# A change to a kernel

A Trainium2 kernel in raw Bass. Each change is traced through the code before it is run; then its result is given, and at the end why.

## The inputs

From the reference program:

~~~python
D_MODEL = 1024
BATCH = 1
SEQ = 512
DEPTH = 2
N_A_LAYERS = DEPTH // 2
N_B_LAYERS = DEPTH - N_A_LAYERS
CONV_WIDTH = 3
D_FF = 2816
N_HEADS = 8
QK_NOPE_DIM = 128
QK_ROPE_DIM = 64
V_HEAD_DIM = 128
Q_LORA_RANK = 512
KV_LORA_RANK = 256
ROPE_THETA = 10000.0
RMS_EPS = 1e-6
Q_BLOCK = 128
DEPTH_2 = 1
HEAD_DIM = 64
A_GROUPS = 4
A_WIDTH = A_GROUPS * HEAD_DIM
CHUNK = 128
B_HEADS = 6
B_WIDTH = B_HEADS * HEAD_DIM
DIL_PAIRS = ((128, 1), (512, 4), (2048, 16))
C_HEADS_PER_GROUP = 2
C_GROUPS = len(DIL_PAIRS)
C_HEADS = C_GROUPS * C_HEADS_PER_GROUP
C_WIDTH = C_HEADS * HEAD_DIM
C_DILATIONS = tuple(d for (w, d) in DIL_PAIRS for _ in range(C_HEADS_PER_GROUP))
N_OFFSETS = DIL_PAIRS[0][0] // DIL_PAIRS[0][1] + 1
MIX_WIDTH = A_WIDTH + B_WIDTH + C_WIDTH
IN_WIDTH = 2 * A_WIDTH + 3 * B_WIDTH + 3 * C_WIDTH
EPS = 1e-6
N_MOD = 6
_drawn_inputs = setup_inputs
def setup_inputs(seed=0):
    out = dict(first_inputs(seed))
    for name, value in second_inputs(seed + 1).items():
        if name != "x":
            out[name + "_2"] = value
    return out
def setup_inputs(seed=0):
    import zlib
    import numpy as np
    out = dict(_drawn_inputs(seed))
    spreads = {}
    factors = {'b_mix_norm': 8.0,
     'b_q_norm': 8.0,
     'kv_in_norm': 8.0,
     'kv_norm': 8.0,
     'ffn_norm': 2.939,
     'g_sgu_2': 5.374,
     'conv_b_2': 4.281,
     'b_sp_2': 2.811}
    for name, (base, spread) in spreads.items():
        noise = np.random.default_rng([zlib.crc32(name.encode()), seed]).standard_normal(out[name].shape)
        drawn = base * np.exp(spread * noise) if base else spread * noise
        out[name] = __import__('jax').numpy.asarray(drawn.astype(out[name].dtype))
    for name, factor in factors.items():
        out[name] = (out[name] * factor).astype(out[name].dtype)
    return out
~~~

## The kernel

This version passes the check below. Parts that the changes do not touch are left out, as marked.

~~~python
from contextlib import ExitStack
import numpy as np
import concourse.bass as bass
from concourse import mybir
F32 = mybir.dt.float32
F32R = mybir.dt.float32r
I32 = mybir.dt.int32
BF16 = mybir.dt.bfloat16
ACT = mybir.ActivationFunctionType
ALU = mybir.AluOpType
AX_X = mybir.AxisListType.X
P = 128
D = 1024
KD = D // P
S = 512
D_FF = 2816
FF = D_FF // P
HEADS = 8
NOPE, ROPE, VD = 128, 64, 128
Q_LORA, KV_LORA = 512, 256
KQ, KKV = Q_LORA // P, KV_LORA // P
# ... lines 22 to 24 left out
HD = 64
A_W, B_W, C_W = 256, 384, 384
GROUPS = A_W // HD
B_HEADS = B_W // HD
QK_SCALE = HD ** -0.5
# ... lines 30 to 37 left out
def vec_layout():
    at, out = 0, {}
    for name, n in (("a_mix", KD), ("a_conv", CONV * KD), ("b_mix", KD), ("q_norm", KQ), ("kv_in", KD),
                    ("kv_norm", KKV), ("ffn_norm0", KD), ("ffn_norm1", KD), ("ffn_conv0", CONV * 2 * FF),
                    ("ffn_conv1", CONV * 2 * FF), ("final", KD), ("b_ada", 6 * KD), ("g_mix", KD),
                    ("g_ffn", KD), ("ffn_conv2", CONV * 2 * FF), ("conv_b", 2 * FF), ("g_final", KD),
                    ("b_sp", GROUPS), ("inv_freq", 1), ("sin_sign", 1)):
        out[name] = (at, n)
        at += n
    out["width"] = at
# ... lines 48 to 54 stand in the diff
    out["width"] = at
    return out
PHASES = (
    ("A_CH", 16, [1]), ("A_B", 8, [1]), ("A_OUT", 8, [1]),
    ("UP0", 2 * FF, [1]), ("DN0", 24, [0, 0, 1]),
    ("DKV", 3, [1]), ("DQ", 4, [1]), ("UKV", 4, [4]), ("UQ", 6, [2]), ("WO", 8, [1]),
# ... lines 61 to 75 left out
def build(nc, w_tiles, ada_tiles, c_in, x_in, vec_in, const_in, rope_in, mask1_in, mask2_in, gsgu_in, wsp_in, pos_in, out):
    T0, M0, DONE_T, DONE_M = schedule()
# ... lines 78 to 81 left out
    with ctx:
# ... lines 83 to 86 left out
        X = sb("X", [P, KD, S])
# ... lines 88 to 94 left out
        cos_t = sb("cos_t", [P, S])
        sin_t = sb("sin_t", [P, S])
        rb = sb("rb", [P, S])
# ... lines 98 to 100 left out
        AT = sb("AT", [P, 2, S])
        RA = sb("RA", [P, S])
        RB = sb("RB", [P, S])
# ... lines 104 to 121 left out
        CG = sb("CG", [P, S], F32, st)
        CU = sb("CU", [P, S], F32, st)
# ... lines 124 to 131 left out
        KR = sb("KR", [P, S], F32, st)
        QN = sb("QN", [P, HEADS, S], F32, st)
        QR = sb("QR", [P, HEADS // 2, S], F32, st)
# ... lines 135 to 145 left out
        FT = sb("FT", [P, 12, S], F32, st)
# ... lines 147 to 175 left out
        ps = [ctx.enter_context(nc.psum_tensor(f"ps{i}", [P, S], F32)) for i in range(8)]
        MIXED = (ps[7], ps[4])
        s_in = {n: sem(f"s_in_{n}") for n in ("x0", "x1", "x2", "x3", "c", "vec", "const", "rope", "gsgu", "wsp", "mask", "pos")}
# ... lines 179 to 182 left out
        s_ev = sem("s_ev")
# ... lines 184 to 201 left out
        s_dve = sem("s_dve")
# ... lines 203 to 211 left out
        s_aux = sem("s_aux")
        s_auxev = sem("s_auxev")
# ... lines 214 to 229 left out
        s_trig = sem("s_trig")
# ... lines 231 to 260 left out
        def cc(name):
            return cst[:, C[name][0]:C[name][0] + C[name][1]]
        def at(t, i):
            return t[:, i, :] if isinstance(i, int) else t[:, bass.ds(i, 1), :].rearrange("p a b -> p (a b)")
        def f32(ap):
            return ap.bitcast(F32)
        ADA_AT = ((0, 1), (2,), (3, 4), (5,))
        NORM_CHUNKS = [KD, KD, KD, KKV, KQ, KD, KD, KD, KD]
        N_A, N_F0, N_KV, N_LK, N_LQ, N_F1, N_FIN, N_F2, N_END = range(9)
# ... lines 270 to 279 stand in the diff
            if i < 2 * B_HEADS:
                STEPS_B.append((i // 4 * 2, 3 - i % 4))
            if i >= 2:
                STEPS_B.append(((i - 2) // 4 * 2 + 1, 3 - (i - 2) % 4))
        BLOCKS_B = len(STEPS_B)
# ... lines 285 to 288 left out
        class Chain:
# ... lines 290 to 296 left out
            def step(self, ins):
                ins.then_inc(self.s, 1)
                self.n += 1
            def wait(self):
                self.eng.wait_ge(self.s, self.n if self.i is None else self.i * self.per + self.n)
            def link(self, ins):
                self.step(ins)
                self.wait()
# ... lines 305 to 352 left out
        def _(pool):
# ... lines 354 to 362 left out
            pool.wait_ge(s_in["wsp"], 16)
# ... lines 364 to 372 left out
        def _(act):
            ch = Chain(act, s_act)
            act.dma_start(vec[:, :], vec_in).then_inc(s_in["vec"], 16)
            for m in range(4):
                act.dma_start(X[:, 2 * m:2 * m + 2, :], x_in[:, 2 * m:2 * m + 2, :]).then_inc(s_in[f"x{m}"], 16)
            act.dma_start(crow[:, :], c_in).then_inc(s_in["c"], 16)
            act.dma_start(cst[:, :], const_in).then_inc(s_in["const"], 16)
            act.dma_start(cos_t[:, :], rope_in[0]).then_inc(s_in["rope"], 16)
            act.dma_start(sin_t[:, :], rope_in[1]).then_inc(s_in["rope"], 16)
            act.dma_start(gsgu[:, :], gsgu_in).then_inc(s_in["gsgu"], 16)
# ... lines 383 to 403 left out
            def residual(phase, tiles_per_m, gname, n, second=False):
                per = 4 * tiles_per_m
                def body(i):
                    for k in range(4):
# ... lines 408 to 411 left out
                        act.wait_ge(s_ev, m + (M0[phase] + 1))
# ... lines 413 to 437 left out
            act.wait_ge(s_in["vec"], 16)
            for m in range(KD):
                if m % 2 == 0:
                    act.wait_ge(s_in[f"x{m // 2}"], 16)
                nc.scalar.activation(XH[:, m, :], X[:, m, :], ACT.Copy, scale=vcol("a_mix", m)).then_inc(s_xh, 1)
# ... lines 443 to 448 left out
            act.wait_ge(s_in["c"], 16)
# ... lines 450 to 470 left out
            for m in range(KD):
                nc.scalar.activation(QXH[:, m, :], X[:, m, :], ACT.Copy, scale=vcol("b_mix", m)).then_inc(s_xh, 1)
                if m % 4 == 3:
                    ahead(T0["DKV"] + 1 + m // 4)
            for k in range(KKV):
                act.wait_ge(s_ev, M0["DKV"] + k + 1)
# ... lines 477 to 480 left out
            for m in range(KKV):
                act.wait_ge(s_nb, NB_KV + m + 1)
                nc.scalar.activation(CLH[:, m, :], CL[:, m, :], ACT.Copy, scale=vcol("kv_norm", m)).then_inc(s_lh, 1)
            for k in range(KQ):
                if k > 1:
                    ahead(T0["DQ"] + k)
                act.wait_ge(s_ev, M0["DQ"] + k + 1)
# ... lines 488 to 491 left out
            for m in range(KQ):
                act.wait_ge(s_nb, NB_Q + m + 1)
                nc.scalar.activation(XH[:, m, :], QL[:, m, :], ACT.Copy, scale=vcol("q_norm", m)).then_inc(s_lh, 1)
# ... lines 495 to 501 left out
            for a in range(BLOCKS_A + 1):
# ... lines 503 to 511 left out
                if b >= 0:
                    L = (b % 4 + 1) * P
                    act.wait_ge(s_rs, b + 1)
                    nc.scalar.activation(PB[b % 4][:, 0:L], PB[b % 4][:, 0:L], ACT.Copy,
                                         scale=stat[:, 3, b:b + 1]).then_inc(s_pn, 1)
# ... lines 517 to 523 left out
            act.dma_start(MK1[:, :, :], mask1_in).then_inc(s_in["mask"], 16)
            act.dma_start(MK2[:, :], mask2_in).then_inc(s_in["mask"], 16)
            act.dma_start(WS[:, :, :], wsp_in).then_inc(s_in["wsp"], 16)
            act.dma_start(posi[:, :], pos_in).then_inc(s_in["pos"], 16)
# ... lines 528 to 535 left out
            for k in range(22):
                ahead(T0["IN2"] + k)
                if k == 6:
                    act.wait_ge(s_arg, 1)
                    nc.scalar.activation(sin_t[:, :], RA[:, :], ACT.Sin, scale=vcol("sin_sign", 0)).then_inc(s_trig, 1)
                    act.wait_ge(s_arg, 2)
                    nc.scalar.activation(cos_t[:, :], RB[:, :], ACT.Sin).then_inc(s_trig, 1)
                if k == 7:
                    act.wait_ge(s_auxev, AUX_2 + 4)
# ... lines 545 to 550 left out
            for c in range(A_W // P):
                act.wait_ge(s_aux, AUX_YA + c + 1)
                nc.scalar.activation(XH[:, c, :], ps[5 + (AUX_YA + c) % 2][:, :], ACT.Copy).then_inc(s_y2h, 1)
# ... lines 554 to 605 left out
        def _(dve):
# ... lines 607 to 617 left out
            def inverse(n, dst):
                dve.wait_ge(s_root, n + 1)
                v.reciprocal(dst[:, :], dst[:, :]).then_inc(s_rb, 1)
# ... lines 621 to 625 left out
            def product(M, i=0, per=0):
                dve.wait_ge(s_pe, i * per + DONE_M[M])
            def residual(phase, tiles_per_m, e, gname, n, gate=None, beside=None, second=False):
                per = 4 * tiles_per_m
                def body(i):
                    for k in range(4):
# ... lines 632 to 634 left out
                        if gate is None:
                            ins = v.tensor_tensor(at(X, m), bank, at(X, m), ALU.add)
                        else:
                            g = gm[:, gate, m:m + 1] if isinstance(m, int) else \
                                gm[:, gate, :][:, bass.ds(m, 1)]
                            ins = v.scalar_tensor_tensor(at(X, m), bank, g, at(X, m), ALU.mult, ALU.add)
                        ins.then_inc(s_ev, 1)
# ... lines 642 to 644 left out
                        if second:
                            dve.wait_ge(s_sq2, m + 1)
                            dve.wait_ge(s_acc2, m + 2)
                            v.tensor_tensor(rbl[:, :], rbl[:, :], AT[:, k % 2, :], ALU.add).then_inc(s_acc2, 1)
# ... lines 649 to 655 left out
            def up(f, phase, deferred):
                w = f"ffn_conv{f}"
                zero_pads()
                def body(i):
                    for j in range(2):
                        jj = i * 2 + j
                        for half, (pad, dst) in enumerate(((TG, CG), (TU, CU))):
                            M = M0[phase] + 2 * j + half
                            product(M, i, 4)
                            if deferred:
                                ins = v.tensor_tensor(pad[:, 2:S + 2], ps[M % 4][:, :], rb[:, :], ALU.mult)
                            else:
                                ins = v.tensor_copy(pad[:, 2:S + 2], ps[M % 4][:, :])
                            ins.then_inc(s_ev, 1)
                            dve.wait_ge(s_ev, i * 4 + (M + 1))
                            if half == 0:
                                conv(dst[:, :], pad, w, jj, 2 * FF, lambda ins: ins.then_inc(s_gc, 1))
# ... lines 673 to 675 left out
                        if deferred:
                            ins = v.tensor_tensor(CU[:, :], CU[:, :], CG[:, :], ALU.mult)
                        else:
                            ins = v.scalar_tensor_tensor(CU[:, :], CU[:, :], vcol("conv_b", jj + FF), CG[:, :],
                                                         ALU.add, ALU.mult)
                        ins.then_inc(s_h, 1)
# ... lines 682 to 684 left out
            ch.link(v.memset(acc[:, :], 0.0))
# ... lines 686 to 690 left out
            inverse(N_A, rb)
            def adaln(i, q):
                a = i * 6 + q
                dve.wait_ge(s_ada_in[q], i * 16 + 16)
                dst = mod[:, a:a + 1] if isinstance(a, int) else mod[:, bass.ds(a, 1)]
                w = ada[:, q, :]
                v.scalar_tensor_tensor(w, w, 1.0, crow[:, :], ALU.mult, ALU.mult, accum_out=dst).then_inc(s_ada, 1)
            dve.wait_ge(s_cact, 1)
            def a_ch(i):
                for k in range(2):
                    for half, dst in enumerate((CG, CU)):
                        M = M0["A_CH"] + 2 * k + half
                        product(M, i, 4)
                        v.tensor_tensor(dst[:, :], ps[M % 4][:, :], rb[:, :], ALU.mult).then_inc(s_ev, 1)
                    dve.wait_ge(s_ev, i * 4 + (M + 1))
                    ch.link(v.tensor_tensor(TG[:, 2:S + 2], CG[:, :], CU[:, :], ALU.mult))
                    conv(at(CV, i * 2 + k), TG, "a_conv", i * 2 + k, KD, ch.link)
# ... lines 708 to 710 left out
            def a_b(i):
                for k in range(4):
                    j, M = i * 4 + k, M0["A_B"] + k
                    product(M, i, 4)
                    v.tensor_tensor(CG[:, :], ps[M % 4][:, :], rb[:, :], ALU.mult).then_inc(s_ev, 1)
                    dve.wait_ge(s_ev, i * 4 + (M + 1))
# ... lines 717 to 728 left out
            ch.link(v.tensor_tensor(mod[:, :], mod[:, :], vec[:, b0:b0 + 6 * KD], ALU.add))
            for row, (part, g) in enumerate(((1, "g_mix"), (4, "g_ffn"))):
                ch.step(v.scalar_tensor_tensor(gm[:, row, :], mod[:, part * KD:(part + 1) * KD], 1.0,
                                               vec[:, V[g][0]:V[g][0] + KD], ALU.add, ALU.mult))
            for row, part in ((2, 2), (3, 5)):
                ch.link(v.tensor_scalar(gm[:, row, :], mod[:, part * KD:(part + 1) * KD], 1.0, None, ALU.add))
            ch.link(v.tensor_tensor(gm[:, 0, :], gm[:, 0, :], vec[:, V["final"][0]:V["final"][0] + KD], ALU.mult))
            inverse(N_F0, rb)
# ... lines 737 to 762 stand in the diff
                v.tensor_copy(dst, ps[5 + aux % 2][:, :] if src is None else src(ps[5 + aux % 2]))\
                    .then_inc(s_auxev, 1)
            for m in range(KD):
                lo_half(QXH[:, m, :], QXL[:, m, :], X[:, m, :], vcol("b_mix", m), (s_xh, KD * E_Q + m + 1), s_xl)
            for k in range(KKV):
# ... lines 768 to 781 stand in the diff
                add_square(N_LQ, k, k)
            for t in range(HEADS // 2):
                for g in range(2):
                    h, M = 2 * t + g, M0["UKV"] + 4 * t + 2 * g
                    product(M)
                    v.tensor_copy(KN[:, h, :], ps[M % 4][:, :]).then_inc(s_ev, 1)
                    if t > 0:
                        take(AUX_V + h - 2, VT[:, h - 2, :])
                    to_aux(AUX_V + h, M + 1)
                if t == 0:
                    inverse(N_LQ, rbl)
                    for m in range(KQ):
                        v.tensor_tensor(QL[:, m, :], QL[:, m, :], rbl[:, :], ALU.mult).then_inc(s_nb, 1)
                if t == 1:
# ... lines 796 to 812 stand in the diff
            def head_lo(h):
                dve.wait_ge(s_oh, h + 1)
                v.tensor_tensor(OL[:, h, :], ps[h % 2][:, :], f32(OH[:, h, :]), ALU.subtract).then_inc(s_ol, 1)
            for a in range(BLOCKS_A + 3):
                if a < BLOCKS_A:
                    L = (a % 4 + 1) * P
                    dve.wait_ge(s_s, a + 1)
                    ch.link(v.reduce_max(stat[:, 0, a:a + 1], ps[SB[a % 4]][:, 0:L], AX_X))
# ... lines 821 to 823 left out
                if 0 <= b:
# ... lines 825 to 828 left out
                    v.tensor_copy(AT[:, b % 2, 0:L], ps[6 + b % 2][:, 0:L]).then_inc(s_ptc, 1)
# ... lines 830 to 835 left out
            head_lo(HEADS - 1)
            residual("WO", 1, E_F1, "ffn_norm1", N_F1)
            inverse(N_F1, rb)
# ... lines 839 to 842 left out
            def spread(dst, src):
                v.tensor_tensor(dst[:, :].rearrange("p (n q) -> p n q", n=4),
                                cc("ident").unsqueeze(1).to_broadcast([P, 4, P]),
                                src.unsqueeze(2).to_broadcast([P, 4, P]), ALU.mult).then_inc(s_dg, 1)
            def token_inverse(n):
                dve.wait_ge(s_root, n + 1)
                ch.link(v.reciprocal(nt[:, 4, :], nt[:, 2, :]))
                spread(RA, nt[:, 4, :])
            dve.wait_ge(s_ssum, N_FIN + 2)
            ch.link(v.tensor_scalar(nt[:, 0, :], ps[4][:, 0:4], 1.0 / D, EPS, ALU.mult, ALU.add))
            ch.link(v.reciprocal(nt[:, 0, :], nt[:, 0, :]))
            ch.link(v.tensor_tensor(nt[:, 1, :], ps[4][:, 4:8], nt[:, 0, :], ALU.mult))
            v.tensor_scalar(nt[:, 1, :], nt[:, 1, :], 1.0 / D, EPS, ALU.mult, ALU.add).then_inc(s_ms, 1)
            dve.wait_ge(s_root, N_FIN + 1)
            ch.link(v.reciprocal(nt[:, 4, :], nt[:, 3, :]))
            ch.link(v.tensor_tensor(nt[:, 4, :], nt[:, 4, :], nt[:, 2, :], ALU.mult))
            spread(RA, nt[:, 4, :])
            spread(RB, nt[:, 2, :])
            dve.wait_ge(s_bc, 1)
            def modulated(e, nb0, row, shift, r):
                for m in range(KD + 1):
                    if m < KD:
                        if m >= 2:
                            dve.wait_ge(s_xl, KD * e + m - 1)
                        v.scalar_tensor_tensor(AT[:, m % 2, :], X[:, m, :], gm[:, row, m:m + 1], r[:, :],
                                               ALU.mult, ALU.mult).then_inc(s_nb, 1)
                    if m >= 1:
                        k = m - 1
                        dve.wait_ge(s_xh, KD * e + k + 1)
                        v.scalar_tensor_tensor(XL[:, k, :], AT[:, k % 2, :],
# ... lines 873 to 879 left out
            two_pi = 2.0 * np.pi
# ... lines 881 to 885 left out
            def positions():
                dve.wait_ge(s_in["pos"], 16)
                ch.link(v.tensor_copy(rbl[:, :], posi[:, :]))
                ch.link(v.tensor_scalar(rbl[:, :], rbl[:, :], vcol("inv_freq", 0), None, ALU.mult))
            def angle(dst, quarter):
                ch.link(v.tensor_scalar(acc[:, :], rbl[:, :], 1.0 / two_pi, quarter, ALU.mult, ALU.add))
                ch.link(v.tensor_scalar(acc[:, :], acc[:, :], magic, None, ALU.add))
                ch.link(v.tensor_scalar(acc[:, :], acc[:, :], -magic, None, ALU.add))
                ch.link(v.scalar_tensor_tensor(dst[:, :], acc[:, :], -part1, rbl[:, :], ALU.mult, ALU.add))
                ch.link(v.scalar_tensor_tensor(dst[:, :], acc[:, :], -part2, dst[:, :], ALU.mult, ALU.add))
                ch.link(v.scalar_tensor_tensor(dst[:, :], acc[:, :], -part3, dst[:, :], ALU.mult, ALU.add))
                ch.link(v.tensor_scalar(dst[:, :], dst[:, :], quarter * two_pi, limit, ALU.add, ALU.min))
                v.tensor_scalar(dst[:, :], dst[:, :], -limit, None, ALU.max).then_inc(s_arg, 1)
            def in_tile(k):
# ... lines 900 to 909 stand in the diff
                                    ALU.mult).then_inc(s_ev, 1)
            def blocks(bank):
                return bank[:, :].rearrange("p (n f) -> p n f", n=4)
            def in_take(k):
                aux = AUX_2 + k
                if k < 2:
                    take(aux, VV[:, :, k * P:(k + 1) * P], blocks)
                elif k < 4:
                    take(aux, U[:, :, (k - 2) * P:(k - 1) * P], blocks)
                elif k == 4:
                    take(aux, CV0[:, :, :], blocks)
                elif k < 7:
# ... lines 922 to 931 stand in the diff
                dve.wait_ge(s_gelu, 1)
                ch.link(v.tensor_tensor(VN[:, :, :], VV[:, :, :], VV[:, :, :], ALU.mult))
                v.reduce_sum(vst[:, 0, :], by_group(VN[:, :, :]), AX_X).then_inc(s_vs, 1)
            def v_norm():
                dve.wait_ge(s_vr, 1)
                ch.link(v.reciprocal(vst[:, 2, :], vst[:, 1, :]))
                ch.link(v.tensor_tensor(by_group(VN[:, :, :]), by_group(VV[:, :, :]),
                                        vst[:, 2, :].unsqueeze(2).to_broadcast([P, 4 * GROUPS, HD]), ALU.mult))
                dve.wait_ge(s_in["gsgu"], 16)
# ... lines 941 to 951 left out
            for k in range(22):
# ... lines 953 to 957 left out
                if k == 3:
                    positions()
                    angle(RA, 0.0)
                if k == 5:
                    angle(RB, 0.25)
                    ch.link(v.memset(acc[:, :], 0.0))
# ... lines 964 to 969 left out
            for c in range(A_W // P):
                dve.wait_ge(s_y2h, c + 1)
                v.tensor_tensor(XL[:, c, :], ps[5 + (AUX_YA + c) % 2][:, :], f32(XH[:, c, :]), ALU.subtract)\
# ... lines 973 to 979 left out
            def softplus(b):
# ... lines 981 to 986 left out
                ch.link(v.scalar_tensor_tensor(sp[:, kb * P:S], ZB[b % 6][:, 0:N], 0.0, EB[b % 3][:, 0:N],
                                               ALU.max, ALU.add))
                v.tensor_tensor(sp[:, kb * P:kb * P + P], sp[:, kb * P:kb * P + P], cc("strict"), ALU.mult)\
                    .then_inc(s_sp, 1)
            def exponent(b):
# ... lines 992 to 996 left out
                v.tensor_tensor(Z[:, 0:P], Z[:, 0:P], cc("strict_neg"), ALU.add).then_inc(s_wa, 1)
# ... lines 998 to 1011 left out
            dve.wait_ge(s_in["mask"], 32)
# ... lines 1013 to 1055 left out
        def _(pe):
            mm = nc.tensor.matmul
            def tile_ready(t, i=0, per=0):
                pe.wait_ge(s_lo, i * per + (t + 1))
            def bank_free(M, i=0, per=0):
                if M >= 4:
                    pe.wait_ge(s_ev, i * per + (M - 3))
                elif not isinstance(i, int) or i > 0:
                    pe.wait_ge(s_ev, i * per + (M - 3))
# ... lines 1065 to 1080 left out
            def sum_squares(n):
                pe.wait_ge(s_acc, SQ0[n + 1])
                mm(ps[4][:, :], cc("ones"), acc[:, :], start=True, stop=True).then_inc(s_ssum, 1)
            def token_squares(src, col):
                for n in range(4):
                    last = mm(ps[4][:, col + n:col + n + 1], src[:, n * P:(n + 1) * P], cc("ones")[:, 0:1],
                              start=True, stop=True)
                last.then_inc(s_ssum, 1)
            def spread(count, bank, src):
                pe.wait_ge(s_dg, count)
                mm(bank[:, :], cc("ones"), src[:, :], start=True, stop=True).then_inc(s_bc, 1)
            def a_ch(i):
                start = isinstance(i, int)
                for k in range(4):
                    wide(T0["A_CH"] + k, M0["A_CH"] + k, i, 4, inputs(E_A) if start and k == 0 else None)
                    if start and k == 2:
                        pe.wait_ge(s_in["const"], 16)
                        sum_squares(N_A)
            repeat(pe, 4, a_ch, peel=1)
            def a_b(i):
                for k in range(4):
                    wide(T0["A_B"] + k, M0["A_B"] + k, i, 4)
            repeat(pe, 2, a_b)
            def out_product(phase, src, ready):
                def body(i):
                    for k in range(4):
                        wide(T0[phase] + k, M0[phase] + k, i, 4, ready if k == 0 else None, src)
                repeat(pe, KD // 4, body)
            out_product("A_OUT", (MH, ML), lambda k: pe.wait_ge(s_yl, k + 1))
            def up(f, phase, e, n):
                def body(i):
                    start = isinstance(i, int)
                    for k in range(4):
                        wide(T0[phase] + k, M0[phase] + k, i, 4, inputs(e) if start and k == 0 else None)
                        if start and k == 0 and n is not None:
                            sum_squares(n)
                repeat(pe, FF // 2, body, peel=1)
            def down(f, phase):
                def body(i):
                    for k in range(4):
                        M = M0[phase] + k
# ... lines 1122 to 1126 left out
                            pe.wait_ge(s_hl, FF * f + BLK * j + n)
                            for b in range(n):
                                c = BLK * j + b
                                last = dot(ps[M % 4][:, :], t, b, HH[:, c, :], HL[:, c, :], c == 0, c == FF - 1)
                            last.then_inc(s_pe, 1)
# ... lines 1132 to 1142 stand in the diff
                    pe.wait_ge(s_auxev, aux - 1)
                for n in range(4):
                    src = AT[:, aux % 2, n::4] if strided else AT[:, aux % 2, n * P:(n + 1) * P]
                    last = nc.tensor.transpose(ps[5 + aux % 2][:, n * P:(n + 1) * P], src, cc("ident"))
                last.then_inc(s_aux, 1)
            for k in range(3):
                wide(T0["DKV"] + k, M0["DKV"] + k, before=inputs(E_KV) if k == 0 else None)
                if k == 0:
                    sum_squares(N_KV)
            for k in range(KQ):
# ... lines 1153 to 1159 stand in the diff
                    M = M0["UKV"] + 4 * t + j
                    bank_free(M)
                    for k in range(KKV):
                        if t == 0 and j == 0:
                            pe.wait_ge(s_ll, k + 1)
                        last = dot(ps[M % 4][:, :], T0["UKV"] + t, 2 * j + k, CLH[:, k, :], CLL[:, k, :],
                                   k == 0, k == KKV - 1)
# ... lines 1167 to 1169 left out
                    if t > 0 and j % 2 == 0:
                        h = 2 * (t - 1) + j // 2
                        turn(AUX_V + h, M0["UKV"] + 2 * h + 1)
            for t in range(6):
                tile_ready(T0["UQ"] + t)
                for j in range(2):
                    M = M0["UQ"] + 2 * t + j
                    bank_free(M)
                    for k in range(KQ):
                        if t == 0 and j == 0:
                            pe.wait_ge(s_ll, KKV + k + 1)
                        last = dot(ps[M % 4][:, :], T0["UQ"] + t, KQ * j + k, XH[:, k, :], XL[:, k, :],
                                   k == 0, k == KQ - 1)
                    last.then_inc(s_pe, 1)
# ... lines 1184 to 1192 stand in the diff
            for a in range(BLOCKS_A + 4):
                if a < BLOCKS_A:
                    h, qb = a // 4, a % 4
                    L, half = (qb + 1) * P, h % 2 * HD
                    bank = ps[SB[a % 4]]
                    if a >= 4:
                        pe.wait_ge(s_p, a - 3)
                    mm(bank[:, 0:L], QN[:, h, qb * P:L], KN[:, h, 0:L], start=True, stop=False)
                    mm(bank[:, L - P:L], mask16[:, 0, :], mask16[:, 1, :], start=False, stop=False,
                       skip_group_check=True)
                    mm(bank[:, 0:L], QR[half:half + HD, h // 2, qb * P:L], KR[half:half + HD, 0:L],
                       start=False, stop=True).then_inc(s_s, 1)
                b = a - 2
                if 0 <= b < BLOCKS_A:
# ... lines 1207 to 1209 left out
                    for kb in range(b % 4 + 1):
                        last = nc.tensor.transpose(ps[6 + b % 2][:, kb * P:(kb + 1) * P],
                                                   PB[b % 4][:, kb * P:(kb + 1) * P], cc("ident"))
                    last.then_inc(s_pt, 1)
                b = a - 4
                if 0 <= b:
# ... lines 1216 to 1219 left out
                    for kb in range(qb + 1):
                        last = mm(ps[h % 2][:, qb * P:(qb + 1) * P], VT[:, h, kb * P:(kb + 1) * P],
                                  AT[:, b % 2, kb * P:(kb + 1) * P], start=kb == 0, stop=kb == qb)
                    last.then_inc(s_pv, 1)
            pe.wait_ge(s_ol, HEADS)
# ... lines 1225 to 1230 left out
            token_squares(rbl, 4)
            spread(1, ps[4], RA)
            spread(2, ps[7], RB)
            n_in = 22
            def second_trip(k):
# ... lines 1236 to 1243 stand in the diff
                    second_trip(k - 1)
                if k == 12:
                    pe.wait_ge(s_ws, 1)
                    pe.wait_ge(s_vn, 1)
                    for g in range(GROUPS):
                        last = mm(MIXED[g // 2][:, (g % 2) * 256:(g % 2) * 256 + 256]
# ... lines 1250 to 1253 left out
            for c in range(A_W // P):
                aux = AUX_YA + c
                pe.wait_ge(s_auxev, aux - 1 if c == 0 else AUX_YA)
                for n in range(4):
                    last = nc.tensor.transpose(ps[5 + aux % 2][:, n * P:(n + 1) * P], YA[:, n, c * P:(c + 1) * P],
                                               cc("ident"))
                last.then_inc(s_aux, 1)
            pe.wait_ge(s_ev, M0["IN2"] + n_in)
            for b in range(BLOCKS_B + 5):
                if b < BLOCKS_B:
# ... lines 1264 to 1267 left out
                    mm(ps[Z_BANK[b % 3]][:, 0:N], FT[half:half + HD, 9 + h // 2, kb * P:(kb + 1) * P],
                       FT[half:half + HD, 6 + h // 2, kb * P:S], start=True, stop=True).then_inc(s_z, 1)
                c = b - 3
                if 0 <= c < BLOCKS_B:
# ... lines 1272 to 1274 left out
                    if last_c is not None:
                        pe.wait_ge(s_wa, last_c + 1)
                    mid = (kb + 1) * P
                    if kb < 3:
                        mm(bank[:, mid:S], cc("strict"), SP[:, last_c % 8, mid:S], start=False, stop=True,
                           skip_group_check=True)
                        mm(bank[:, mid:S], cc("tri"), sp[:, mid:S], start=False, stop=True, skip_group_check=True)
                    mm(bank[:, kb * P:mid], cc("tri"), sp[:, kb * P:mid], start=True, stop=True,
                       skip_group_check=True).then_inc(s_r, 1)
                c = b - 5
                if 0 <= c:
# ... lines 1286 to 1290 left out
                    mm(ps[7 - h // 2 % 2][half:half + HD, kb * P:S], BV[:, kb, h * HD:(h + 1) * HD],
                       WT[c % 3][:, 0:S - kb * P], start=kb == 3, stop=True, skip_group_check=True)\
                        .then_inc(s_bo, 1)
            pe.wait_ge(s_qk, 1 + HEADS // 2 + 2 * (C_W // P))
            pe.wait_ge(s_wa, BLOCKS_B)
            for u in range(8 + 3):
                if u < 8:
# ... lines 1298 to 1300 left out
                    mm(ps[u % 2][:, :], FT[half:half + HD, 0, r::4], FT[half:half + HD, 3, :], start=True, stop=True)
                    for g in (1, 2):
                        last = mm(ps[2 + u % 2][:, (g - 1) * P:g * P], FT[half:half + HD, g, r::4],
                                  FT[half:half + HD, 3 + g, r::4], start=True, stop=True)
                    last.then_inc(s_cz, 1)
                b = u - 2
                if 0 <= b < 8:
# ... lines 1308 to 1310 left out
                    for n in range(6):
                        last = nc.tensor.transpose(ps[4 + n // 4][:, n % 4 * P:(n % 4 + 1) * P],
                                                   PC[b % 3][:, n * P:(n + 1) * P], cc("ident"))
                    last.then_inc(s_ct, 1)
                b = u - 3
                if 0 <= b:
# ... lines 1317 to 1320 left out
                    dst = ps[6 + r % 2]
                    for kb in range(4):
                        mm(dst[half:half + HD, 0:P], CV0[:, kb, half:half + HD], PCT[b % 2][:, kb * P:(kb + 1) * P],
                           start=kb == 0, stop=kb == 3)
                    for g in (1, 2):
                        last = mm(dst[half:half + HD, g * P:(g + 1) * P],
# ... lines 1327 to 1333 left out
            spread(3, ps[4], RA)
# ... lines 1335 to 1338 left out
            spread(4, ps[4], RA)
def constants():
    C = const_layout()
    i = np.arange(P)
    c = np.zeros((P, C["width"]), np.float32)
# ... lines 1344 to 1350 stand in the diff
    put("strict", i[:, None] < i[None, :])
    put("strict_neg", np.where(i[:, None] < i[None, :], 0.0, NEG))
# ... lines 1353 to 1359 stand in the diff
    k = np.arange(S)
    for r in range(4):
        q = r + 4 * i
        d = q[:, None] - k[None, :]
        mask1[:, r, :] = np.where((d >= 0) & (d < N_OFFSETS), 0.0, NEG)
    d = i[:, None] - i[None, :]
    mask2 = np.concatenate([np.where(d >= 0, 0.0, NEG), np.where((d >= 0) & (d % 4 == 0), 0.0, NEG)], 1)
    return c, rope, mask1, mask2.astype(np.float32), inv2[row][:, None], sign[:, None]
def kernel(**inputs):
    import concourse.bacc as _bacc
    from concourse.bass_utils import run_bass_kernel_spmd as _run
    a = {k: np.asarray(v) for k, v in inputs.items()}
    const, rope, mask1, mask2, inv2, sign = constants()
# ... lines 1373 to 1376 left out
    parts = {
# ... lines 1378 to 1384 left out
        "inv_freq": inv2, "sin_sign": sign,
    }
    vec = np.ascontiguousarray(np.concatenate([parts[n] for n in V if n != "width"], axis=1))
    assert vec.shape == (P, V["width"])
    def tiles(w, cols=None):
        w = w if cols is None else w[:, cols]
        kc, n = w.shape[0] // P, w.shape[1] // P
        t = w.reshape(kc, P, n, P).transpose(2, 0, 1, 3)
        if kc > BLK:
            pad = -kc % BLK
            t = np.concatenate([t, np.zeros((n, pad, P, P), t.dtype)], axis=1)
        t = t.reshape(-1, BLK, P, P).transpose(0, 2, 1, 3)
        return t.reshape(-1, P, TILE)
    def interleave(*starts):
        firsts, n = starts[:-1], starts[-1]
        return np.concatenate([np.arange(f + j * P, f + (j + 1) * P) for j in range(n) for f in firsts])
    hw = np.arange(NOPE + ROPE)
    uq_cols = np.concatenate([h * (NOPE + ROPE) + hw[NOPE:] for h in range(HEADS)]
                             + [h * (NOPE + ROPE) + hw[:NOPE] for h in range(HEADS)])
    dkv_cols = np.concatenate([np.arange(KV_LORA + ROPE), KV_LORA + np.arange(ROPE)])
    offs = np.cumsum([0, A_W, A_W, B_W, B_W, B_W, C_W, C_W, C_W])
    a_u, a_v, b_q, b_k, b_v, c_q, c_k, c_v = [np.arange(offs[i], offs[i + 1]) for i in range(8)]
    in2_cols = np.concatenate([a_v, a_u, c_v, b_v, c_q, c_k, b_q, b_k])
    up_cols = interleave(0, D_FF, FF)
    w_all = np.ascontiguousarray(np.concatenate([
        tiles(a["a_w_in"][0], interleave(D, 2 * D, KD)), tiles(a["a_w_in"][0], np.arange(D)),
# ... lines 1411 to 1434 left out
~~~

## The check

Each version is built for the chip and then run in the instruction-level simulator with its race detector on. The run must end, and the outputs must be finite and agree with the reference within bounds. A version can fail by a data race, a semaphore race, a deadlock, NaN or inf, wrong values, a read of memory that it has not written, or a refusal by the build. The simulator fills memory that was never written with NaN and refuses most reads of bytes that still belong to an earlier tile.

## Change 1, to the kernel above

~~~diff
--- before.py
+++ after.py
@@ -48,7 +48,7 @@
     return out
 def const_layout():
     at, out = 0, {}
-    for name, n in (("ident", P), ("swap", P), ("ones", P), ("tri", P), ("causal_neg", P), ("strict", P),
+    for name, n in (("ident", P), ("ones", P), ("tri", P), ("causal_neg", P), ("strict", P),
                     ("strict_neg", P)):
         out[name] = (at, n)
         at += n
@@ -270,10 +270,9 @@
         SQ0 = [sum(NORM_CHUNKS[:i]) for i in range(10)]
         E_A, E_F0, E_KV, E_Q, E_F1, E_M2, E_F2 = range(7)
         NB_KV, NB_Q, NB_M2, NB_F2 = 0, KKV, KKV + KQ, KKV + KQ + KD
-        AUX_KR, AUX_V, AUX_QR = 0, 1, 1 + HEADS
-        AUX_2 = AUX_QR + HEADS // 2
+        AUX_V, AUX_2 = 0, HEADS
         N_TOK = 2 * (A_W // P) + C_W // P + B_W // P
-        AUX_YA = AUX_2 + N_TOK + 2 * (C_W // P)
+        AUX_YA = AUX_2 + N_TOK
         BLOCKS_A = 4 * HEADS
         STEPS_B = []
         for i in range(2 * B_HEADS + 2):
@@ -737,26 +736,33 @@
             up(0, "UP0", True)
             residual("DN0", 3, E_KV, "kv_in", N_KV)
             inverse(N_KV, rb)
-            def to_aux(aux, M, scale=None, by=None):
+            def to_aux(aux, M):
                 product(M)
                 if aux >= 2:
                     dve.wait_ge(s_aux, aux - 1)
-                if by is not None:
-                    ins = v.tensor_tensor(AT[:, aux % 2, :], ps[M % 4][:, :], by[:, :], ALU.mult)
-                elif scale is not None:
-                    ins = v.tensor_scalar(AT[:, aux % 2, :], ps[M % 4][:, :], scale, None, ALU.mult)
-                else:
-                    ins = v.tensor_copy(AT[:, aux % 2, :], ps[M % 4][:, :])
-                ins.then_inc(s_ev, 1)
+                v.tensor_copy(AT[:, aux % 2, :], ps[M % 4][:, :]).then_inc(s_ev, 1)
             ropes = [0]
-            def rope(aux, dst):
+            def rope(M, dst, scale=1.0, by=None):
                 if ropes[0]:
                     dve.wait_ge(s_qk, ropes[0])
                 ropes[0] += 1
-                dve.wait_ge(s_aux, aux + 1)
-                v.tensor_tensor(RB[:, :], ps[5 + aux % 2][:, :], sin_t[:, :], ALU.mult).then_inc(s_auxev, 1)
-                ch.link(v.tensor_tensor(RA[:, :], AT[:, aux % 2, :], cos_t[:, :], ALU.mult))
-                dve.wait_ge(s_auxev, aux + 1)
+                product(M)
+                x = ps[M % 4]
+                if by is not None:
+                    v.tensor_tensor(RA[:, :], x[:, :], by[:, :], ALU.mult).then_inc(s_ev, 1)
+                    dve.wait_ge(s_ev, M + 1)
+                    x = RA
+                for row in range(0, P, 32):
+                    other = row ^ 32
+                    ch.step(v.scalar_tensor_tensor(RB[row:row + 32, :], x[other:other + 32, :], scale,
+                                                   sin_t[other:other + 32, :], ALU.mult, ALU.mult))
+                ins = v.scalar_tensor_tensor(RA[:, :], x[:, :], scale, cos_t[:, :], ALU.mult, ALU.mult)
+                if by is None:
+                    ins.then_inc(s_ev, 1)
+                    dve.wait_ge(s_ev, M + 1)
+                    ch.wait()
+                else:
+                    ch.link(ins)
                 v.tensor_tensor(dst, RA[:, :], RB[:, :], ALU.add).then_inc(s_qk, 1)
             def take(aux, dst, src=None):
                 dve.wait_ge(s_aux, aux + 1)
@@ -768,14 +774,13 @@
                 product(M0["DKV"] + k)
                 v.tensor_tensor(CL[:, k, :], ps[(M0["DKV"] + k) % 4][:, :], rb[:, :], ALU.mult).then_inc(s_ev, 1)
                 add_square(N_LK, k, k)
-            to_aux(AUX_KR, M0["DKV"] + KKV, by=rb)
+            dve.wait_ge(s_in["rope"], 32)
+            rope(M0["DKV"] + KKV, KR[:, :], by=rb)
             inverse(N_LK, rbl)
             for m in range(KKV):
                 v.tensor_tensor(CL[:, m, :], CL[:, m, :], rbl[:, :], ALU.mult).then_inc(s_nb, 1)
             for m in range(KKV):
                 lo_half(CLH[:, m, :], CLL[:, m, :], CL[:, m, :], vcol("kv_norm", m), (s_lh, m + 1), s_ll)
-            dve.wait_ge(s_in["rope"], 32)
-            rope(AUX_KR, KR[:, :])
             for k in range(KQ):
                 product(M0["DQ"] + k)
                 v.tensor_tensor(QL[:, k, :], ps[(M0["DQ"] + k) % 4][:, :], rb[:, :], ALU.mult).then_inc(s_ev, 1)
@@ -796,17 +801,13 @@
                     for m in range(KQ):
                         lo_half(XH[:, m, :], XL[:, m, :], QL[:, m, :], vcol("q_norm", m), (s_lh, KKV + m + 1), s_ll)
             for p in range(HEADS // 2):
-                to_aux(AUX_QR + p, M0["UQ"] + p)
+                rope(M0["UQ"] + p, QR[:, p, :])
                 if p < 2:
                     take(AUX_V + HEADS - 2 + p, VT[:, HEADS - 2 + p, :])
-                if p >= 1:
-                    rope(AUX_QR + p - 1, QR[:, p - 1, :])
             for h in range(HEADS):
                 M = M0["UQ"] + HEADS // 2 + h
                 product(M)
                 v.tensor_copy(QN[:, h, :], ps[M % 4][:, :]).then_inc(s_ev, 1)
-                if h == 0:
-                    rope(AUX_QR + HEADS // 2 - 1, QR[:, HEADS // 2 - 1, :])
             dve.wait_ge(s_in["const"], 16)
             v.tensor_copy(mask16[:, 0, :], cc("ident")).then_inc(s_m16, 1)
             v.tensor_copy(mask16[:, 1, :], cc("causal_neg")).then_inc(s_m16, 1)
@@ -900,10 +901,10 @@
                 M, aux = M0["IN2"] + k, AUX_2 + k
                 if k < N_TOK:
                     to_aux(aux, M)
-                elif k < N_TOK + 3:
-                    to_aux(aux, M, scale=QK_SCALE)
                 elif k < N_TOK + 6:
-                    to_aux(aux, M)
+                    if k == N_TOK:
+                        dve.wait_ge(s_trig, 2)
+                    rope(M, FT[:, k - N_TOK, :], scale=QK_SCALE if k < N_TOK + 3 else 1.0)
                 else:
                     product(M)
                     v.tensor_scalar(FT[:, k - N_TOK, :], ps[M % 4][:, :], QK_SCALE if k < N_TOK + 9 else 1.0, None,
@@ -922,10 +923,6 @@
                     take(aux, CV12[:, :, (k - 5) * P:(k - 4) * P], blocks)
                 elif k < 10:
                     take(aux, BV[:, :, (k - 7) * P:(k - 6) * P], blocks)
-                elif k < 16:
-                    if k == 10:
-                        dve.wait_ge(s_trig, 2)
-                    rope(aux, FT[:, k - N_TOK, :])
             def by_group(t):
                 return t.rearrange("p n (g c) -> p (n g) c", g=GROUPS)
             def v_squares():
@@ -1132,11 +1129,6 @@
                 repeat(pe, KD // 4, body)
             up(0, "UP0", E_F0, N_F0)
             down(0, "DN0")
-            def swap(aux, M):
-                pe.wait_ge(s_ev, M + 1)
-                if aux >= 2:
-                    pe.wait_ge(s_auxev, aux - 1)
-                mm(ps[5 + aux % 2][:, :], cc("swap"), AT[:, aux % 2, :], start=True, stop=True).then_inc(s_aux, 1)
             def turn(aux, M, strided=False):
                 pe.wait_ge(s_ev, M + 1)
                 if aux >= 2:
@@ -1153,7 +1145,6 @@
                 wide(T0["DQ"] + k, M0["DQ"] + k, before=inputs(E_Q) if k == 0 else None, src=(QXH, QXL))
                 if k == 0:
                     sum_squares(N_LK)
-                    swap(AUX_KR, M0["DKV"] + 2)
             for t in range(HEADS // 2):
                 tile_ready(T0["UKV"] + t)
                 for j in range(4):
@@ -1184,9 +1175,6 @@
                     if t == 0:
                         h = HEADS - 2 + j
                         turn(AUX_V + h, M0["UKV"] + 2 * h + 1)
-                    p = 2 * t + j - 1
-                    if 0 <= p < HEADS // 2:
-                        swap(AUX_QR + p, M0["UQ"] + p)
             pe.wait_ge(s_qk, 1 + HEADS // 2)
             pe.wait_ge(s_ev, M0["WO"])
             pe.wait_ge(s_m16, 2)
@@ -1236,8 +1224,6 @@
                 aux, M = AUX_2 + k, M0["IN2"] + k
                 if k < N_TOK:
                     turn(aux, M, strided=k in (5, 6))
-                elif k < N_TOK + 6:
-                    swap(aux, M)
             for k in range(n_in):
                 wide(T0["IN2"] + k, M0["IN2"] + k, before=inputs(E_M2) if k == 0 else None)
                 if k >= 1:
@@ -1344,7 +1330,6 @@
     def put(name, a):
         c[:, C[name][0]:C[name][0] + C[name][1]] = a
     put("ident", i[:, None] == i[None, :])
-    put("swap", (i[:, None] // 64 == i[None, :] // 64) & ((i[:, None] + 32) % 64 == i[None, :] % 64))
     put("ones", 1.0)
     put("tri", i[:, None] >= i[None, :])
     put("causal_neg", np.where(i[None, :] <= i[:, None], 0.0, NEG))
@@ -1353,7 +1338,7 @@
     inv = (1.0 / (np.float32(THETA) ** (np.arange(0, ROPE, 2, dtype=np.float32) / np.float32(ROPE)))).astype(np.float32)
     ang = np.arange(S, dtype=np.float32)[:, None] * inv[None, :]
     row = i % 32
-    sign = np.where(i % 64 < 32, -1.0, 1.0).astype(np.float32)
+    sign = np.where(i % 64 < 32, 1.0, -1.0).astype(np.float32)
     rope = np.stack([np.cos(ang).T[row], np.sin(ang).T[row] * sign[:, None]]).astype(np.float32)
     inv2 = (np.float32(THETA) ** (-np.arange(0, HD, 2, dtype=np.float32) / np.float32(HD))).astype(np.float32)
     mask1 = np.zeros((P, 4, S), np.float32)
~~~

### Trace

1. Hunks in order.
 - `const_layout`: drops `swap`, so `cst` narrows by P columns.
 - AUX constants: `AUX_V` 1→0, `AUX_2` 13→8, `AUX_YA` 29→18. Slots `AT[:, aux%2]` and banks `5+aux%2` shift parity.
 - `to_aux`: only the plain copy remains.
 - `rope`: reads `ps[M%4]` directly, moves rows by 32 through four partial instructions into RB, and increments `s_ev` itself.
 - DKV/DQ: the KR rope moves ahead of `inverse(N_LK, rbl)`, and the `s_in["rope"]` wait moves with it.
 - UQ: `rope(M0["UQ"]+p, QR[:, p, :])` runs without lag.
 - `in_tile`/`in_take`: ropes run at k=10..15, and the `s_trig` wait moves.
 - PE: `swap` and its three call sites are gone.
 - Host: the `swap` matrix is gone and `sign` is flipped.

2. Rotation and sign. Old RB[r] was x[r^32]·sin[r]·sign[r], with sign −1 for r%64<32. New RB[r] is x[r^32]·sin_t[r^32]. For r=0, other=32, and the new sign there is −1. For r=32, other=0 gives +1. For r=64, other=96 gives −1. The frequency row is `i % 32`, equal for r and r^32. The second table is built by `ACT.Sin, scale=vcol("sin_sign", 0)` from the same returned `sign`, and sine is odd. Cosine carries no sign. Both ropes keep their values.

3. Operand rules. `row` takes 0, 32, 64, 96 and `other` takes 32, 0, 96, 64, with 32 partitions each. Without `by`, in0 is PSUM and in1 is SBUF, so only one PSUM tensor is read. With `by`, in0 is RA and in1 is sin_t, both starting at `other`. The Trainium skill's VectorE page makes two SBUF inputs dangerous only if they start in different quadrants; these start in the same one. The output starts in another quadrant than the inputs; by that page an output's start quadrant can only hold the instruction. PSUM is not written.

4. `rope` without `by`, UQ p=0. `s_qk>=1` makes the KR add's reads of RA and RB finished. `product(M)` waits for PE. Four steps write RB, and a fifth instruction writes RA with `s_ev`. Then `wait_ge(s_ev, M+1)` and `ch.wait()` cover RA and all four RB steps before the add. Every earlier product has one `s_ev` increment (KN copy, `to_aux`, QL), so M+1 is exactly this one.

5. Can PE refill `ps[M%4]` while a step still reads it? `bank_free` waits on `s_ev`, which sits on the fifth reader. The four other readers are earlier on VectorE, described as strict FIFO with a next op starting after the pipe drains. The later completion therefore stands after their reads. No second engine reads the bank.

6. `rope` with `by=rb`. RA is written with `s_ev` and waited for at M+1. Four steps read RA into RB, then `RA = RA*cos_t` overwrites RA with no wait on those steps. This is a write after read on one queue: step 4 reads rows 64..95 and the next instruction writes all rows. The hazard measured in the Trainium skill is a read after a write; here the older instruction has consumed its input before the next one starts. `ch.link(ins)` then waits for all five steps, because the chain count is cumulative. The printed code does wait in two comparable cases (`s_qk` in `rope`, `s_xl` in `modulated`), so a detector that counts such pairs would object. This stays the weakest point.

7. KR placement. `dve.wait_ge(s_in["rope"], 32)` precedes it, and those DMAs are issued at the head of the ACT queue, so no cycle arises. `rb` is still the KV inverse. KR is written before CL scaling. `product(M0["DKV"]+2)` implies that PE has passed DN0, so HH/HL reads are over. KR's overlay lies in left-out lines.

8. Waits that went with `swap`: PE's `s_ev` and `s_auxev`, and DVE's `s_aux` and `s_auxev`. Recount of `s_aux`: 8 V turns, 10 IN2 turns, 2 YA turns, total 20. Recount of `s_auxev`: 8 takes, then 10, reaching 18.
 - V: h=0,1 have aux 0,1 and no wait; they are the first users of the two slots in this sequence. h=2 waits `s_aux>=1`, reached by the turn after UKV j=0 at t=1, with `take(0)` just before. PE's turn 2 waits `s_auxev>=1`. No cycle.
 - Last V: turn 6 waits `s_auxev>=5`, and turn 7 waits 6. DVE takes them after ropes p=0 and p=1, whose products 0 and 1 precede those turns on PE. `take(7)` needs `s_aux>=8`, which is met.

9. Takes 6 and 7 were formerly also covered by the old `wait_ge(s_auxev, aux+1)` inside later ropes. Now PE enters attention through `s_qk>=5` and `s_ev>=M0["WO"]`. Do these order the copies out of banks 5 and 6 and into VT? Ropes p=2,3 and eight QN copies follow `take(7)` on the same FIFO engine. Their completions come after it, so banks and VT are settled.

10. IN2. k=0: aux 8, `s_aux>=7` is already met (8). PE waits `s_auxev>=7`, met. k=9: aux 17 waits `s_aux>=16`, the turn for k=7, issued after wide(8). ACT's `AUX_2+4`=12 is reached by takes 0..3. k=10: `s_trig>=2` needs ACT's k==6 step, which needs `s_arg` 2 from DVE k=5; both precede. Afterwards RA and RB are free of ACT reads, as the Sin outputs are complete. Ropes 10..15 wait `s_qk` 5..10; the final count is 11, equal to PE's `1 + 4 + 6`. k=16..21 are unchanged.

11. YA: c=0 has aux 18, bank 5, and waits `s_auxev>=17`, covering take 16, the bank's last user. c=1 has aux 19, bank 6, and waits 18, covering take 17. ACT waits 19 and 20, both reached. DVE uses the same `(AUX_YA + c) % 2`. Later guards are left out; the order of banks 5 and 6 is exchanged here, and nothing printed shows a conflict.

12. Overwriting sin_t/cos_t at ACT k==6: the last old-table reader is rope p=3, far before `s_arg` on DVE. FT[0] is written at k=10 rather than k=11; PE reads FT only after `s_ev` reaches M0["IN2"]+22 and, in the last block, `s_qk>=11`.

13. Weighing. Values, counts and operands agree. The riskiest new access is the in-place RA overwrite of step 6, closed by FIFO order on VectorE and by `ch.link(ins)` before the add. The second is the bank release through the fifth reader's `s_ev`. Unseen guards on banks 5 and 6 leave some doubt. The forecast is that the version passes, with a data race as the likeliest alternative.

Verdict before the run: it passes the check (chance of passing: 76 in 100).

### Result

The version failed with a data race.

~~~text
RaceCondition: Single-core race (core 0)
WRITE(RA) without proper synchronization with prior op READ(RA) which is DVE instruction #436, but this WRITE is only synchronized with DVE instructions through #435.
Prior Instruction I-3077 : DVE TensorScalarPtr wait:S[s_ev]>=87 out=[dt.float32@RB_set:[[512, 32], [1, 512]]] in=[dt.float32@RA_set+16384:[[512, 32], [1, 512]], 1, dt.float32@sin_t_set+16384:[[512, 32], [1, 512]]] op0=AluOpType.mult reverse0=False op1=AluOpType.mult reverse1=False apply_transpose=False is_tensor_scalar_addr=False is_scalar_tensor_tensor=True is_tensor_tensor_scan=False negate_second_output=False  update:S[s_dve]++1
Current Instruction I-3081 : DVE TensorScalarPtr out=[dt.float32@RA_set:[[512, 128], [1, 512]]] in=[dt.float32@RA_set:[[512, 128], [1, 512]], 1, dt.float32@cos_t_set:[[512, 128], [1, 512]]] op0=AluOpType.mult reverse0=False op1=AluOpType.mult reverse1=False apply_transpose=False is_tensor_scalar_addr=False is_scalar_tensor_tensor=True is_tensor_tensor_scan=False negate_second_output=False  update:S[s_dve]++1
~~~

## Trying a fix

Step 6 found this pair. `#436`, `I-3077`, is the first of the four `RB` steps (`row` 0, `other` 32, offset 32 times 512 = 16384); `I-3081` is the in-place `RA` product. `ch.wait()` on `s_dve` must precede that product.

~~~diff
--- before.py
+++ after.py
@@ -757,4 +757,6 @@
                     ch.step(v.scalar_tensor_tensor(RB[row:row + 32, :], x[other:other + 32, :], scale,
                                                    sin_t[other:other + 32, :], ALU.mult, ALU.mult))
+                if by is not None:
+                    ch.wait()
                 ins = v.scalar_tensor_tensor(RA[:, :], x[:, :], scale, cos_t[:, :], ALU.mult, ALU.mult)
                 if by is None:
~~~

The added `ch.wait()` makes the `RA` product wait for all four readers, whose increments `ch.step` has already counted in `ch.n`. No semaphore count changes, and only earlier instructions are waited for, so no deadlock arises. The branch without `by` reads PSUM and needs no such wait. The remaining risk is a second fault hidden behind the first: `KR` written earlier, or the exchanged banks 5 and 6 against left-out guards. Chance of passing: 80 in 100.

The patched version passed the check.

The run confirms that waiting for the four row steps before the cosine product ends the race, and that neither the earlier `KR` write nor the exchanged banks 5 and 6, a guess at left-out guards, fails this check; the patched version was not run on a chip. The wait is real order and cures the fault. It makes the order independent of how VectorE starts queued instructions; whether a chip needed it is taken up below. The printed code shows no other place to mend.

## Why change 1 failed

The deciding rule comes from the message: a write needs a wait or an explicit drain covering an earlier read, even when both are on VectorE. The kernel before change 1 had no such overwrite: its cosine product read `AT` and wrote `RA`; between ropes, `s_qk` covered the earlier add's read of `RA`.

On a chip the pair looks harmless. By the Trainium skill's VectorE page, an instruction whose output starts in another quadrant than the last output into that memory is held until every earlier Vector instruction finishes. The last step writes `RB[96:128]`, quadrant 3, and `ins` writes from quadrant 0. That page calls this a model without a vendor document, and it was not run on a chip.

The trace in hindsight. Step 6 found the exact pair, then closed it wrongly: "the older instruction has consumed its input before the next one starts". It assumed that queue order satisfies the race detector. The same step named the evidence against this: the printed `dve.wait_ge(s_qk, ropes[0])` guards `RA` and `RB`, and the `s_xl` wait in `modulated` guards `AT`, though reader and writer both sit on VectorE. Step 13 also offered `ch.link(ins)` as cover, which waits only after the write.

Step 5 states too broadly that the next op starts after the pipe drains: the same page adds that an op which is not held starts earlier. Step 6 argues for its claim about consumed input only from the measured hazard being a read after a write, and that does not show that a write after a read is safe. The quadrant rule, touched in step 3 and not applied, was the sounder ground for this pair. It also holds the fifth instruction in the path without `by`.

The second risk, PE released through the fifth reader's `s_ev`, is also in the patched version, where the check reports nothing. The recounts of `s_aux`, `s_auxev` and `s_qk` stand.

To carry over. When a change makes an instruction overwrite a buffer in place after other instructions on the same engine read it, look for a semaphore wait or an explicit drain between those reads and the overwrite; a wait after the overwrite does not satisfy this race detector. Judge the chip separately, on VectorE by the held rule.
